# A change to a kernel

A Trainium2 kernel in Tile. Each change is traced through the code before it is run; then its result is given, and at the end why.

## The inputs

From the reference program:

~~~python
D_MODEL = 1024
BATCH = 1
SEQ = 256
DEPTH = 1
F32 = jnp.float32
MEM_LEN = 256
DIFF_HEADS = 8
DIFF_HEAD_DIM = 64
DIFF_V_DIM = 2 * DIFF_HEAD_DIM
ROPE_THETA = 500000.0
ROT_DIM = DIFF_HEAD_DIM // 4
Q_BLOCK = 128
GDN_HEADS = 8
GDN_HEAD_DIM = 128
CONV_WIDTH = 4
CHUNK = 64
MEM_HEADS = 4
MEM_HEAD_DIM = D_MODEL // MEM_HEADS
N_EXPERTS = 32
TOP_K = 4
EXPERT_FF = D_MODEL
SWIGLU_LIMIT = 7.0
SWIGLU_ALPHA = 1.702
EXPERT_BLOCK = 128
DEEPNORM_ALPHA = (2 * DEPTH) ** 0.25
DEEPNORM_BETA = (8 * DEPTH) ** -0.25
DIFF_QK_W = DIFF_HEADS * 2 * DIFF_HEAD_DIM
DIFF_V_W = DIFF_HEADS * DIFF_V_DIM
GDN_W = GDN_HEADS * GDN_HEAD_DIM
IN_SPLITS = (DIFF_QK_W, DIFF_QK_W, DIFF_V_W, GDN_W, GDN_W, GDN_W, GDN_W,
             GDN_HEADS, GDN_HEADS, D_MODEL, D_MODEL)
IN_PROJ_W = 3 * DIFF_QK_W + 4 * GDN_W + 2 * GDN_HEADS + 2 * D_MODEL
kernel_name = "hybrid_diffattn_gdn_moe_deepnorm"
~~~

The reference program's inputs, by name, type and shape:

~~~text
x: float32 [1, 256, 1024]
mem: float32 [1, 256, 1024]
positions: int32 [1, 256]
w_in: float32 [1, 1024, 9232]
diff_lambda_q1: float32 [1, 64]
diff_lambda_k1: float32 [1, 64]
diff_lambda_q2: float32 [1, 64]
diff_lambda_k2: float32 [1, 64]
diff_subln_g: float32 [1, 128]
w_diff_o: float32 [1, 1024, 1024]
gdn_conv_w: float32 [1, 4, 3072]
gdn_A_log: float32 [1, 8]
gdn_dt_bias: float32 [1, 8]
gdn_norm_g: float32 [1, 128]
w_gdn_o: float32 [1, 1024, 1024]
w_mix_o: float32 [1, 1024, 1024]
ln1_g: float32 [1, 1024]
ln1_b: float32 [1, 1024]
w_cq: float32 [1, 1024, 1024]
w_ck: float32 [1, 1024, 1024]
w_cv: float32 [1, 1024, 1024]
w_co: float32 [1, 1024, 1024]
ln2_g: float32 [1, 1024]
ln2_b: float32 [1, 1024]
w_router: float32 [1, 1024, 32]
b_router: float32 [1, 32]
w_exp_in: float32 [1, 32, 1024, 2048]
b_exp_in: float32 [1, 32, 2048]
w_exp_out: float32 [1, 32, 1024, 1024]
b_exp_out: float32 [1, 32, 1024]
ln3_g: float32 [1, 1024]
ln3_b: float32 [1, 1024]
~~~

## The kernel

This version passes the check below. Parts that the changes do not touch are left out, as marked.

~~~python
import math
from contextlib import ExitStack
import numpy as np
import concourse.bacc as bacc
import concourse.bass as bass
import concourse.tile as tile
from concourse import mybir
from concourse.bass_utils import run_bass_kernel_spmd
from concourse.masks import make_identity
from concourse._compat import with_exitstack
F32 = mybir.dt.float32
F32R = mybir.dt.float32r
BF16 = mybir.dt.bfloat16
I32 = mybir.dt.int32
U32 = mybir.dt.uint32
AF = mybir.ActivationFunctionType
OP = mybir.AluOpType
AX = mybir.AxisListType
P = 128
D = 1024
T = 256
NT = T // P
KT = D // P
E = 32
CAP = 64
HD = 8
NB = (2, 3, 3)
NRING = (3, 3, 3)
NG = 2
NS = 2
PX = 17
ALPHA = 2.0 ** 0.25
LAMBDA_INIT = 0.8 - 0.6 * math.exp(0.0)
NEG = -1.0e30
BIG = 3.0e38
ROPE_THETA = 500000.0
ROT = 16
DQ, DK, DV, GQ, GK, GV, GZ, GB, GA, GTA, GTB = (
    0, 1024, 2048, 3072, 4096, 5120, 6144, 7168, 7176, 7184, 8208)
@with_exitstack
def layer_kernel(ctx, tc, a, out, dbg=None):
    nc = tc.nc
    dbg = dbg or {}
    def probe(name, src):
        if name in dbg:
            nc.sync.dma_start(dbg[name], src)
    PSUM = bass.MemoryType.PSUM
    left, right = ExitStack(), ExitStack()
    def pool(stack, name, bufs=1, side="left"):
        return stack.enter_context(tc.tile_pool(name=name, bufs=bufs, side=side, reuse_waits="tile"))
    stP = ExitStack()
    pg = stP.enter_context(tc.tile_pool(name="pg", bufs=NB[0], space=PSUM, reuse_waits="tile"))
    pj = stP.enter_context(tc.tile_pool(name="pj", bufs=NB[1], space=PSUM, reuse_waits="tile"))
    pp = stP.enter_context(tc.tile_pool(name="pp", bufs=NB[2], space=PSUM, reuse_waits="tile"))
    keep = pool(ctx, "keep")
    ring = pool(ctx, "ring", bufs=NRING[0])
    def gbank(name):
        return pg.tile([P, 512], F32, tag="pg", name=name)
    def jbank(name):
        return pj.tile([P, 512], F32, tag="pj", name=name)
    def bank(name):
        return pp.tile([P, 512], F32, tag="pp", name=name)
    def v4(ps):
        return ps.rearrange("p (u c) -> p u c", u=4)
    def v2(ps, n=2):
        return ps.rearrange("p (u c) -> p u c", u=2)
# ... lines 67 to 75 left out
    def wchunk(view, name, parts=1):
        w = ring.tile([P, 8, 512], F32, tag="ring", name=name)
        n = 512 // parts
        for c in range(0, 512, n):
            nc.sync.dma_start(w[:, :, c:c + n], view[:, :, c:c + n])
        return w
    def sq(name, half):
        return a[name][0].rearrange("(k p) n -> p k n", p=P)[:, :, half * 512:half * 512 + 512]
    def split_load(dst, src, name):
        h, l = dst
        raw = ring.tile([P, KT, T], F32, tag="ring", name=name + "raw")
# ... lines 87 to 96 left out
    def hl_tile(p, tag, name):
        t = p.tile([P, 2, 8, T], F32R, tag=tag, name=name)
        return t[:, 0], t[:, 1]
    feat = wk.tile([P, 8 * 16 + 96 + 2], F32, name="feat")
    convw = feat[:, 128:224].rearrange("p (b w) -> p b w", w=4)
    gng, slg = feat[:, 224:225], feat[:, 225:226]
    rows = tp.tile([P, 16 + 256], F32, tag="u", name="rows")
    alog, dtb = rows[:, 0:8], rows[:, 8:16]
    lamv = rows[:, 16:272].rearrange("p (i d) -> p i d", i=4)
    posi = wk.tile([P, NT], I32, name="posi")
# ... lines 107 to 111 left out
    upper = wk.tile([P, P], F32, name="upper")
    nc.sync.dma_start(upper, a["masks"][:, 0:P])
    msk = mk.tile([P, 2 * P + 7 * 32], F32, name="msk")
    nc.sync.dma_start(msk, a["masks"][:, P:])
    ident = keep.tile([P, P], F32, name="ident")
    make_identity(nc, ident)
    iota_s = keep.tile([P, CAP], F32, name="iota_s")
    nc.gpsimd.iota(iota_s, pattern=[[1, CAP]], base=1, channel_multiplier=0,
                   allow_small_or_imprecise_dtypes=True)
    lgx = wk.tile([P, NT, E + 4], F32, name="lgx")
    m8 = wk.tile([P, NT, 8], F32, name="m8")
    Mk = wk.tile([P, NT, E], BF16, name="Mk")
    rest = wk.tile([P, NT, E + 4], F32, name="rest")
    nm = wk.tile([P, NT], F32, name="nm")
    s4 = keep.tile([P, NT], F32, name="s4")
    ones = wk.tile([P, P], F32, name="ones")
    nc.gpsimd.memset(ones, 1.0)
    def rsqrt(p, v, n, tag, steps=3):
        h = p.tile([P, n], I32, tag=tag + "h", name=tag + "h")
        nc.vector.tensor_scalar(h, v.bitcast(I32), 1, None, op0=OP.arith_shift_right)
        s = p.tile([P, n], I32, tag=tag + "s", name=tag + "s")
        nc.vector.tensor_scalar(s, h, -1.0, float(0x5F3759DF), op0=OP.mult, op1=OP.add)
        y = s.bitcast(F32)
        t = p.tile([P, n], F32, tag=tag + "t", name=tag + "t")
        r = p.tile([P, n], F32, tag=tag + "r", name=tag + "r")
        for _ in range(steps):
# ... lines 138 to 142 left out
    def rsqrt_cols(p, v, n, tag, steps=3, between=None):
        h = p.tile([P, n], I32, tag=tag + "h", name=tag + "h")
        nc.vector.tensor_scalar(h, v.bitcast(I32), 1, None, op0=OP.arith_shift_right)
        s = p.tile([P, n], I32, tag=tag + "s", name=tag + "s")
        nc.vector.tensor_scalar(s, h, -1.0, float(0x5F3759DF), op0=OP.mult, op1=OP.add)
        nh = p.tile([P, n], F32, tag=tag + "v", name=tag + "v")
        nc.vector.tensor_scalar(nh, v, -0.5, None, op0=OP.mult)
        y = s.bitcast(F32)
        t = p.tile([P, n], F32, tag=tag + "t", name=tag + "t")
        r = p.tile([P, n], F32, tag=tag + "r", name=tag + "r")
# ... lines 153 to 167 left out
    abT = tp.tile([P, T], F32, tag="th", name="abT")
# ... lines 169 to 172 left out
    ab = wk.tile([P, NT, 16], F32, name="ab")
# ... lines 174 to 176 left out
    def split(raw, shape, name):
        h = hl.tile(shape, F32R, tag="wh", name=name + "h")
        l = hl.tile(shape, F32R, tag="wl", name=name + "l")
        nc.scalar.activation(h, raw, AF.Copy)
        nc.vector.tensor_tensor(l, raw, h, op=OP.subtract)
        return h, l
    def proj_fm(ps, src, w, cb, name):
        nk = KT // 2
        for q in range(2):
            h, l = split(w[:, q * nk:(q + 1) * nk, cb * P:(cb + 1) * P], [P, nk, P], f"{name}{cb}_{q}")
            for kk in range(nk):
                k = q * nk + kk
                nc.tensor.matmul(ps, h[:, kk, :], src[0][:, k, :], start=k == 0, stop=False)
                nc.tensor.matmul(ps, h[:, kk, :], src[1][:, k, :], start=False, stop=False)
                nc.tensor.matmul(ps, l[:, kk, :], src[0][:, k, :], start=False, stop=k == KT - 1)
# ... lines 192 to 195 left out
        def products(t, k, h, l):
            ts, ps = slice(t * P, (t + 1) * P), pss[t][:, :n]
            nc.tensor.matmul(ps, src[0][:, k, ts], h, start=k == 0, stop=False)
            nc.tensor.matmul(ps, src[0][:, k, ts], l, start=False, stop=False)
            nc.tensor.matmul(ps, src[1][:, k, ts], h, start=False, stop=k == KT - 1)
# ... lines 201 to 214 left out
    def fm_chunk(src, view, name, half, done):
        w = wchunk(view, f"w_{name}{half}")
        def part(pr):
            ps = jbank(f"ps_{name}{half}{pr}")
            for j in range(2):
                proj_fm(ps[:, j * T:(j + 1) * T], src, w, pr * 2 + j, f"w{name}{half}")
            j0 = half * 4 + pr * 2
            done(slice(j0, j0 + 2), v2(ps))
        return [lambda: part(0), lambda: part(1)]
    def fm_pairs(src, view, name, done):
        for half in range(2):
            for part in fm_chunk(src, view(half), name, half, done):
                part()
    def gate_chunk(c):
        i, half = c // 2, c % 2
        return fm_chunk(xT, w_in[14 + c], f"gt{i}", half, lambda js, ps: nc.scalar.activation(
            gates[i][:, js, :], ps, AF.Tanh, scale=0.5))
    goT = hl_tile(A0, "goT", "goT")
    gates = [A0.tile([P, 8, T], F32, tag=f"gate{i}", name=f"gate{i}") for i in range(2)]
# ... lines 234 to 236 left out
    def split_evac(dst, hs, ts, ps, scale, name):
        h, l = dst[0][:, hs, ts], dst[1][:, hs, ts]
        nc.scalar.activation(h, ps, AF.Copy, scale=scale)
        nc.vector.scalar_tensor_tensor(l, ps, scale, h, op0=OP.mult, op1=OP.subtract)
    B32 = [slice(32 * b, 32 * b + 32) for b in range(4)]
    def cmask(i):
        return msk[:, None, 2 * P + 32 * i:2 * P + 32 * i + 32].to_broadcast([P, 4, 32])
    def c4(ps):
        return ps[:, 0:128].rearrange("p (u c) -> p u c", u=4)
    def turn(dst, src):
        nc.vector.transpose(dst.rearrange("p u c -> p (u c)"), src.rearrange("p u c -> p (u c)"))
    def diag(ps, l, r):
        for u in range(4):
            for b in range(4):
                nc.tensor.matmul(ps[B32[b], u * 32:u * 32 + 32], l[B32[b], u, :], r[B32[b], u, :],
                                 start=True, stop=True, tile_position=(32 * b, 32 * b))
    units = [(hl_, c) for hl_ in range(2) for c in range(2)]
    marks = []
    def gdn_proj(g, extra=()):
        res = []
        ws = [ws0.pop() if ws0 else wchunk(w_in[2 * g], f"w_g{g}0"), wchunk(w_in[2 * g + 1], f"w_g{g}1")]
        for i in range(3):
            dst = gp.tile([P, 2, T], F32, tag="qkv"[i] + "T", bufs=2, name=f"{'qkv'[i]}T{g}")
            u = tp.tile([P, 2, T], F32, tag="u", name=f"u{g}{i}")
# ... lines 261 to 272 left out
            th = tp.tile([P, 2, T], F32, tag="th", name=f"th{g}{i}")
# ... lines 274 to 278 left out
        zs = gp.tile([P, NT, 2 * P], F32, tag="zs", bufs=2, name=f"zs{g}")
# ... lines 280 to 285 left out
    def gdn_chain(g, QT, KTt, VT, zs):
        H = [2 * g, 2 * g + 1]
        Hs = slice(2 * g, 2 * g + 2)
        ps_n = gbank(f"ps_n{g}")
        for i, src in enumerate((QT, KTt)):
            s2 = tp.tile([P, 2, T], F32, tag="th", name=f"s2_{i}{g}")
# ... lines 292 to 296 left out
        sn = gp.tile([P, 4, P], F32, tag="vw", name=f"sn{g}").rearrange("p u c -> p (u c)")[:, 0:T]
# ... lines 298 to 301 left out
        ss = gp.tile([P, 2, NT, 2], F32, tag="ss", name=f"ss{g}")
# ... lines 303 to 309 left out
        bk = gp.tile([P, NT, 2], F32, tag="bk", name=f"bk{g}")
        nc.vector.tensor_tensor(bk, beta[:, :, Hs], rk, op=OP.mult)
        bk2 = gp.tile([P, NT, 2], F32, tag="bk2", name=f"bk2{g}")
        nc.vector.tensor_tensor(bk2, bk, rk, op=OP.mult)
        nbkg = gp.tile([P, 2], F32, tag="nbkg", name=f"nbkg{g}")
# ... lines 315 to 321 left out
        qkT = gp.tile([P, 4, P], F32, tag="qkT", name=f"qkT{g}")
# ... lines 323 to 328 left out
        L = gp.tile([P, 4, P], F32, tag="L", name=f"L{g}")
# ... lines 330 to 337 left out
        Lc, Rc, Tc = (gp.tile([P, 4, 32], F32, tag=n, name=f"{n}{g}") for n in ("Lc", "Rc", "Tc"))
# ... lines 339 to 348 left out
        R = gp.tile([P, 4, P], F32, tag="R", name=f"R{g}")
# ... lines 350 to 353 left out
        kx = gp.tile([P, 4, P], F32, tag="kx", name=f"kx{g}")
# ... lines 355 to 360 left out
        vb = gp.tile([P, 4, P], F32, tag="vb", name=f"vb{g}")
# ... lines 362 to 369 left out
        for n in range(4):
            p1 = gbank(f"p1_{g}_{n}")
            diag(p1, Lc, Rc)
            W = gp.tile([P, 4, 32], F32, tag="W", name=f"W{g}_{n}")
# ... lines 374 to 385 left out
        W = gp.tile([P, 4, 32], F32, tag="W", name=f"W{g}_4")
# ... lines 387 to 400 left out
        T6 = gp.tile([P, 4, 64], F32, tag="T6", name=f"T6{g}")[0:64]
# ... lines 402 to 404 left out
        W6 = gp.tile([P, 4, 64], F32, tag="W6", name=f"W6{g}")[0:64]
# ... lines 406 to 410 left out
        go = gp.tile([P, NT, 2, P], F32, tag="go", name=f"go{g}")
# ... lines 412 to 417 left out
        vw = gp.tile([P, 4, P], F32, tag="vw", name=f"vw{g}")
# ... lines 419 to 425 left out
        S = gp.tile([P, 2, P], F32, tag="T6", name=f"S{g}")
# ... lines 427 to 436 left out
        v1 = gp.tile([P, 2, P], F32, tag="W6", name=f"v1{g}")
# ... lines 438 to 446 left out
        gss = gp.tile([P, NT, 2], F32, tag="gss", name=f"gss{g}")
        for c in range(NT):
            for hh in range(2):
                j = tp.tile([P, P], F32, tag="same", bufs=1, name=f"gj{g}{c}{hh}")
                nc.scalar.activation(j, go[:, c, hh, :], AF.Square, accum_out=gss[:, c, hh:hh + 1])
        rq2 = gp.tile([P, NT, 2], F32, tag="rq2", name=f"rq2{g}")
# ... lines 453 to 456 left out
        gsc = gp.tile([P, NT, 2], F32, tag="gsc", name=f"gsc{g}")
# ... lines 458 to 467 left out
    def diff_v(g2):
        w = wchunk(w_in[12 + g2], f"w_dv{g2}")
        dv = dp.tile([P, NT, 512], F32, tag="dv", bufs=1, name=f"dv{g2}")
        pss = proj_tm(xT, w, 0, 512, f"dv{g2}")
        for t in range(NT):
            nc.scalar.activation(dv[:, t], pss[t], AF.Copy)
        return dv
    def diff_qk(g):
        w = wchunk(w_in[8 + g], f"w_d{g}")
        dT = dp.tile([P, 4, T], F32, tag="dT", bufs=1, name=f"dT{g}")
        pss = proj_tm(xT, w, 0, 512, f"d{g}")
        for t in range(NT):
            nm = f"d{g}{t}"
            tok = dp.tile([P, 512], F32, tag="tok", name="tok" + nm)
# ... lines 482 to 486 left out
            r4 = dp.tile([P, 4, 8, 8], F32, tag="r4", bufs=1, name="r4" + nm)
# ... lines 488 to 500 left out
    def diff_attn(g, dT, dv):
        do = dp.tile([P, NT, 2, P], F32, tag="do", bufs=1, name=f"do{g}")
        dss = dp.tile([P, NT, 2], F32, tag="dss", bufs=1, name=f"dss{g}")
        for hh in range(2):
            h = 2 * g + hh
            ex = dp.tile([P, 2, 2, T], F32, tag="ex", name=f"ex{h}")
            mx = dp.tile([P, 2, 2], F32, tag="mx", name=f"mx{h}")
            se = dp.tile([P, 2, 2], F32, tag="se", name=f"se{h}")
# ... lines 509 to 535 left out
            pT = dp.tile([P, 3, P], F32, tag="pT", name=f"pT{h}")
# ... lines 537 to 542 left out
            for t in range(NT):
                j = tp.tile([P, P], F32, tag="same", bufs=1, name=f"dj{h}{t}")
# ... lines 545 to 555 left out
    with tc.issue_after(marks[1].ins), tc.issue_after(marks[0].ins):
        beta = wk.tile([P, NT, HD], F32, name="beta")
        gdec = wk.tile([P, NT, HD], F32, name="gdec")
# ... lines 559 to 561 left out
        spx = wk.tile([P, NT, HD], F32, name="spx")
        spa = wk.tile([P, NT, HD], F32, name="spa")
        spu = wk.tile([P, NT, HD], F32, name="spu")
# ... lines 565 to 582 left out
        Gc = wk.tile([P, NT, HD], F32, name="Gc")
        Gn = wk.tile([P, NT, HD], F32, name="Gn")
        eG = wk.tile([P, NT, HD], F32, name="eG")
        eGl = wk.tile([P, NT, HD], F32, name="eGl")
# ... lines 587 to 592 left out
        upperb = wk.tile([P, P], BF16, name="upperb")
        onesb = wk.tile([P, P], BF16, name="onesb")
        nc.scalar.activation(upperb, upper, AF.Copy)
        nc.scalar.activation(onesb, ones, AF.Copy)
        identb = wk.tile([P, P], BF16, name="identb")
        nc.scalar.activation(identb, ident, AF.Copy)
        addm = wk.tile([P, 2, P], BF16, name="addm")
# ... lines 600 to 602 left out
        lprod = tp.tile([P, 2, 64], F32, tag="th", name="lprod")
        nc.vector.tensor_tensor(lprod[:, 0, :], lamv[:, 0, :], lamv[:, 1, :], op=OP.mult)
        nc.vector.tensor_tensor(lprod[:, 1, :], lamv[:, 2, :], lamv[:, 3, :], op=OP.mult)
        lsum = wk.tile([P, 2], F32, name="lsum")
        nc.vector.tensor_reduce(lsum, lprod, axis=AX.X, op=OP.add)
        nc.scalar.activation(lsum, lsum, AF.Exp)
        nlam = wk.tile([P, 1], F32, name="nlam")
# ... lines 610 to 612 left out
        posf = wk.tile([P, NT], F32, name="posf")
        nc.vector.tensor_copy(posf, posi)
        invf = np.power(np.float32(ROPE_THETA), -np.arange(0, ROT, 2, dtype=np.float32) / np.float32(ROT))
        ang = wk.tile([P, NT, 8], F32, name="ang")
        for i in range(8):
            nc.vector.tensor_scalar(ang[:, :, i], posf, float(invf[i]), None, op0=OP.mult)
        rr = wk.tile([P, NT, 8], F32, name="rr")
        rn = wk.tile([P, NT, 8], F32, name="rn")
        MAGIC = 12582912.0
        TWO_PI = 2.0 * math.pi
# ... lines 623 to 633 left out
        PI_LO = 3.1415925
        nc.vector.tensor_scalar(rr, rr, PI_LO, -PI_LO, op0=OP.min, op1=OP.max)
        nc.vector.tensor_scalar(rn, rn, PI_LO, -PI_LO, op0=OP.min, op1=OP.max)
        sin = wk.tile([P, NT, 8], F32, name="sin")
        cos = wk.tile([P, NT, 8], F32, name="cos")
# ... lines 639 to 659 left out
    def load_ln(name, p, tag):
        gb = p.tile([P, 2, D], F32, tag=tag, bufs=1, name=name + "_gb")
        nc.gpsimd.dma_start(gb[:, 0], a[name + "_g"].to_broadcast([P, D]))
        nc.gpsimd.dma_start(gb[:, 1], a[name + "_b"].to_broadcast([P, D]))
        return gb
    memT = hl_tile(mp_, "memT", "memT")
    xt = mp_.tile([P, NT, D], F32, tag="xt", name="xt")
    nc.gpsimd.dma_start(xt, a["x"][0].rearrange("(t p) d -> p t d", p=P))
    wr = mp_.tile([P, KT, E], F32, name="wr")
    br = mp_.tile([P, E], F32, name="br")
    wrs = mp_.tile([P, 2, E], F32, name="wrs")
    wrb = mp_.tile([P, KT, E], F32, name="wrb")
    lsum = mp_.tile([P, E], F32, name="lsum_r")
    lshift = mp_.tile([P, E], F32, name="lshift")
    mT = hl_tile(mq_, "mT", "mT")
    mkT = mq_.tile([P, 8, T], F32, name="mkT")
    ln1 = load_ln("ln1", mq_, "ln")
    def merge_a(js, ps):
        nc.vector.scalar_tensor_tensor(gates[0][:, js, :], gates[0][:, js, :], 1.0, ps, op0=OP.add, op1=OP.mult)
    def merge_b(js, ps):
        g0, g1 = gates[0][:, js, :], gates[1][:, js, :]
        nc.vector.scalar_tensor_tensor(g1, g1, 1.0, ps, op0=OP.add, op1=OP.mult)
        nc.vector.tensor_tensor(g0, g0, g1, op=OP.add)
        split_evac(mT, js, slice(0, T), g0, 0.5, "mT")
# ... lines 684 to 688 left out
    x2 = late.tile([P, NT, D], F32, name="x2")
    acc = late.tile([P, NT, D], F32, name="acc")
    Rt = late.tile([P, 2 * NT, E], F32, name="Rt")
    posm, Gt = Rt[:, 0:NT], Rt[:, NT:2 * NT]
    cnts = late.tile([P, E], F32, name="cnts")
    ln2T = late.tile([P, KT, 2], F32, name="ln2T")
    nc.gpsimd.dma_start(ln2T, a["ln2_T"])
    def moments(p, halves, tag, early=None):
        mv = p.tile([P, NT, 2], F32, tag="ln_mv", name=tag + "_mv")
        for t in range(NT):
            nc.vector.bn_aggr(mv[:, t], halves[:, t].rearrange("p a b -> p (a b)"))
        ve = p.tile([P, NT], F32, tag="ln_ve", name=tag + "_ve")
        nc.vector.tensor_scalar(ve, mv[:, :, 1], 1e-5, None, op0=OP.add)
        rs = rsqrt_cols(p, ve, NT, "ln", between=early and (lambda: early(mv)))
        nb = p.tile([P, NT], F32, tag="ln_nb", name=tag + "_nb")
        nc.vector.scalar_tensor_tensor(nb, mv[:, :, 0], -1.0, rs, op0=OP.mult, op1=OP.mult)
        return rs, nb
    def residual(src, wname, res, dst, done=None):
        st = wk.tile([P, NT, 2, 6], F32, tag="ln_st", name=wname + "st")
# ... lines 708 to 718 left out
    def turned(src, half, done):
        for t in range(NT):
            ps = bank(f"ps_turn{t}")
            for u in range(4):
                k = half * 4 + u
                nc.tensor.transpose(ps[:, u * P:(u + 1) * P], src[:, t, k * P:(k + 1) * P], ident)
            done(slice(half * 4, half * 4 + 4), slice(t * P, (t + 1) * P), v4(ps))
# ... lines 726 to 728 left out
    def ck_chunk(half):
        return fm_chunk(memT, sq("w_ck", half), "ck", half,
                        lambda js, ps: nc.scalar.activation(mkT[:, js, :], ps, AF.Copy))
# ... lines 732 to 742 left out
    mv_ = mq_.tile([P, NT, D], F32, tag="ln", name="mv_")
# ... lines 744 to 753 left out
    b1 = late.tile([3 * E, 2 * D], BF16, name="b1")
    sel3 = late.tile([3 * E, E], BF16, name="sel3")
    braw = ring2.tile([3 * E, 2 * D], F32, tag="ring2", name="braw")
# ... lines 757 to 780 left out
    cqT = mp_.tile([P, 8, T], F32, tag="xt", name="cqT")
    coT = hl_tile(mp_, "memT", "coT")
    def cross(h):
# ... lines 784 to 788 left out
        mx = tp.tile([P, 2], F32, tag="cmx", name=f"cmx{h}")
        se = tp.tile([P, 2], F32, tag="cse", name=f"cse{h}")
        ex = tp.tile([P, 2, T], F32, tag="u", name=f"cex{h}")
# ... lines 792 to 803 left out
        pT = tp.tile([P, 2, T], F32, tag="th", name=f"cpT{h}")
# ... lines 805 to 818 left out
    x2T = mp_.tile([P, 8, T], F32, tag="xt", name="x2T")
    ps_lg = [gbank(f"ps_lg{t}") for t in range(NT)]
    def router(half):
        turned(x2, half, lambda ks, ts, ps: nc.scalar.activation(x2T[:, ks, ts], ps, AF.Copy))
        for t in range(NT):
            for k in range(half * 4, half * 4 + 4):
                nc.tensor.matmul(ps_lg[t][:, 0:E], x2T[:, k, t * P:(t + 1) * P], wr[:, k, :], start=k == 0,
                                 stop=k == KT - 1)
    st = residual(coT, "w_co", x1, x2, router)
    def without_mean(mv):
        for t in range(NT):
            nc.vector.scalar_tensor_tensor(lgx[:, t, 0:E], lsum, mv[:, t, 0:1], ps_lg[t][:, 0:E],
                                           op0=OP.mult, op1=OP.add)
# ... lines 832 to 850 left out
    nc.tensor.matmul(ps[:, 0:E], upperb, Mk[:, 0], start=True, stop=True)
    nc.tensor.matmul(ps[:, E:2 * E], onesb, Mk[:, 0], start=True, stop=False)
    nc.tensor.matmul(ps[:, E:2 * E], upperb, Mk[:, 1], start=False, stop=True)
    nc.vector.tensor_tensor(posm, ps[:, 0:2 * E].rearrange("p (t e) -> p t e", t=NT), Mk, op=OP.mult)
    nc.tensor.matmul(ps_cnt[:, 0:E], onesb, Mk[:, 0], start=True, stop=False)
    nc.tensor.matmul(ps_cnt[:, 0:E], onesb, Mk[:, 1], start=False, stop=True)
    for t in range(NT):
        nc.scalar.activation(Gt[:, t], rest[:, t, 0:E], AF.Exp, bias=nm[:, t:t + 1], accum_out=s4[:, t:t + 1])
# ... lines 859 to 863 left out
    pg = ctx.enter_context(tc.tile_pool(name="pg2", bufs=2, space=PSUM, reuse_waits="tile"))
    pp = ctx.enter_context(tc.tile_pool(name="pp2", bufs=4, space=PSUM, reuse_waits="tile"))
    px = ctx.enter_context(tc.tile_pool(name="px2", bufs=2, space=PSUM, reuse_waits="tile"))
    stE = ExitStack()
    md = pool(stE, "md", bufs=2, side="right")
    ring3 = pool(ctx, "ring3")
    order = pool(ctx, "order")
    Rp = order.tile([P, 2 * NT, E], F32, name="Rp")
    tab_i = order.tile([1, 2 * E + 2], I32, name="tab_i")
    cnt_i, idx_i = tab_i[:, 0:E + 2], tab_i[:, E + 2:]
    RINGS = [(ring2, "ring2")] * 3 + [(ring, "ring"), (ring3, "r0"), (ring3, "r1"), (ring, "ring"), (ring, "ring"),
                                      (ring3, "r2"), (ring3, "r3")]
    nslot, last = [0], [None]
    def slot(shape, name):
        p, tag = RINGS[nslot[0] % len(RINGS)]
        nslot[0] += 1
        return p.tile(shape, F32, tag=tag, name=name)
    def fetch(dst, view):
        with tc.issue_after(last[0].ins) if last[0] and nslot[0] <= len(RINGS) else ExitStack():
            last[0] = nc.sync.dma_start(dst, view)
    def echunk(shape, view, name, parts=1):
        w = slot(shape, name)
        n = shape[1] // parts
        for k in range(0, shape[1], n):
            fetch(w[:, k:k + n], view[:, k:k + n])
        return w
    w1v = a["w_exp_in"][0].rearrange("e (c k p) n -> e c p k n", k=2, p=P)
    w2v = a["w_exp_out"][0].rearrange("e (c k p) n -> e c p k n", k=4, p=P)
    def of(v, e):
        return v[e] if isinstance(e, int) else v[bass.ds(e, 1)].rearrange("o c p k n -> (o c) p k n")
    def w1_views(e):
        return [([P, 2, 2 * D], of(w1v, e)[c]) for c in range(4)]
    def w2_views(e):
        return [([P, 4, D], of(w2v, e)[c]) for c in range(2)]
    BRANCH = (mybir.EngineType.PE, mybir.EngineType.DVE, mybir.EngineType.Activation)
    class Main:
        n, J, W = CAP, 2, 512
        def gate(self, name):
            return gbank(name)
        def bank(self, name):
            return bank(name)
        def tile(self, name):
            return md.tile([P, self.W], F32, tag="h", bufs=3, name=name)
    class Extra(Main):
        n, J, W = 32, 4, 256
        def gate(self, name):
            return px.tile([P, 512], F32, tag="px", name=name)
        bank = gate
        def tile(self, name):
            return md.tile([P, self.W], F32, tag="hx", bufs=3, name=name)
    main, extra = Main(), Extra()
    def gather(v, xg, oh, n, name, ks=(0, KT)):
        per = min(ks[1] - ks[0], 512 // n)
        for k0 in range(*ks, per):
# ... lines 918 to 922 left out
            for k in range(k0, k0 + per):
                sl = ps[:, (k - k0) * n:(k - k0 + 1) * n]
                if k % 2:
                    nc.vector.tensor_scalar(xg[:, k], sl, ln2T[:, k, 0:1], ln2T[:, k, 1:2], op0=OP.mult, op1=OP.add)
                else:
                    nc.scalar.activation(xg[:, k], sl, AF.Identity, scale=ln2T[:, k, 0:1], bias=ln2T[:, k, 1:2])
    def expert_in(v, sel, xg, chunks, nm, after=None):
        n, W = v.n, v.W
        ps2 = v.gate("pgt" + nm), v.gate("pup" + nm)
        sel = sel.to_broadcast([3 * E, n])
        for i, ps in enumerate(ps2):
            for j in range(v.J):
                nc.tensor.matmul(ps[j * n:(j + 1) * n, :W], sel, b1[:, i * D + j * W:i * D + (j + 1) * W],
                                 start=True, stop=False)
        for c, w in enumerate(chunks):
            for i, ps in enumerate(ps2):
                for kk in range(2):
                    for j in range(v.J):
                        nc.tensor.matmul(ps[j * n:(j + 1) * n, :W], xg[:, 2 * c + kk, :],
                                         w[:, kk, i * D + j * W:i * D + (j + 1) * W],
                                         start=False, stop=c == 3 and kk == 1)
            if after and c == 0:
                after()
        return ps2
    def expert_act(v, ps2, at, nm):
        expert_turn(v, expert_swiglu(v, ps2, nm), at, nm)
    def expert_swiglu(v, ps2, nm):
        W = v.W
        pgt, pup = ps2[0][:, :W], ps2[1][:, :W]
        hg, th, hu = v.tile("hg" + nm), v.tile("th" + nm), v.tile("hu" + nm)
        nc.vector.tensor_scalar(hg, pgt, 7.0, None, op0=OP.min)
        nc.scalar.activation(th, hg, AF.Tanh, scale=0.851)
        nc.vector.scalar_tensor_tensor(hg, th, 1.0, hg, op0=OP.add, op1=OP.mult)
        nc.vector.tensor_scalar(hu, pup, 7.0, -7.0, op0=OP.min, op1=OP.max)
        nc.vector.scalar_tensor_tensor(hu, hu, 1.0, hg, op0=OP.add, op1=OP.mult)
        return hu
    def expert_turn(v, hu, at, nm):
        W = v.W
        pt = v.bank("pt" + nm)
        for u in range(W // P):
            nc.tensor.transpose(pt[:, u * P:(u + 1) * P], hu[:, u * P:(u + 1) * P], ident)
        nc.scalar.activation(at, pt[:, :W], AF.Copy, scale=0.5)
    def expert_out(v, at, w2, swap, nm):
        n, J, W = v.n, v.J, v.W
        U = W // P
        at = at.rearrange("p (u c) -> p u c", c=P)
        py = v.bank("py" + nm)
# ... lines 970 to 978 left out
    def final(t, half, alloc):
        finals[t, half] = ps = alloc(f"pc{t}{half}_last")
        nc.tensor.matmul(ps, ident, acc[:, t, half * 512:half * 512 + 512], start=True, stop=False)
    def add_out(v, ct, y, rows, t, cols, nm):
        if finals:
            ps = finals[t, cols.start // 512]
            nc.tensor.matmul(ps[:, cols.start % 512:cols.start % 512 + cols.stop - cols.start],
                             ct[rows, t * P:(t + 1) * P], y[rows], start=False, stop=v is main)
            return
        pc = v.bank(f"pc{t}" + nm)[:, :cols.stop - cols.start]
        nc.tensor.matmul(pc, ct[rows, t * P:(t + 1) * P], y[rows], start=True, stop=True)
        nc.vector.tensor_tensor(acc[:, t, cols], acc[:, t, cols], pc, op=OP.add)
    def gate_rows(v, og, ct, nm):
        ps = v.bank("pct" + nm)
        for t in range(NT):
            nc.tensor.transpose(ps[:, t * P:(t + 1) * P], og[:, t], ident)
        nc.vector.tensor_copy(ct, ps[:, :T])
    def extra_in(pos, gate, sel, w1, base, at, ct, nm):
        n, J, W = extra.n, extra.J, extra.W
        U = W // P
        oh = md.tile([P, NT, n], F32, tag="ohx", bufs=1, name="oh" + nm)
        og = extra.tile("og" + nm)
        og4 = og.rearrange("p (t j n) -> p t j n", t=NT, j=J)
        xg = md.tile([P, KT, n], F32, tag="xgx", bufs=1, name="xg" + nm)
        nc.vector.scalar_tensor_tensor(oh, pos.to_broadcast([P, NT, n]), -float(base),
                                       iota_s[:, None, 0:n].to_broadcast([P, NT, n]), op0=OP.add, op1=OP.is_equal)
        for t in range(NT):
            nc.vector.tensor_tensor(og4[:, t], oh[:, t, None, :].to_broadcast([P, J, n]),
                                    gate[:, t, :, None].to_broadcast([P, J, n]), op=OP.mult)
        ps = extra.bank("xs" + nm)[:, :W]
        for t in range(NT):
            for j in range(J):
                nc.tensor.matmul(ps[j * n:(j + 1) * n], oh[:, t, :], x2[:, t, j * W:(j + 1) * W],
                                 start=t == 0, stop=t == NT - 1)
        xs = extra.tile("xs" + nm)
        nc.scalar.activation(xs, ps, AF.Copy)
        ps = extra.bank("xt" + nm)
        for u in range(U):
            nc.tensor.transpose(ps[:, u * P:(u + 1) * P], xs[:, u * P:(u + 1) * P], ident)
        gb = [ln2T[:, :, i].rearrange("p (j u) -> p j u", u=U)[:, :, :, None].to_broadcast([P, J, U, n])
              for i in range(2)]
        xv = xg.rearrange("p (j u) n -> p j u n", u=U)
        nc.vector.tensor_tensor(xv, ps[:, :W].rearrange("p (u j n) -> p j u n", u=U, j=J), gb[0], op=OP.mult)
        nc.vector.tensor_tensor(xv, xv, gb[1], op=OP.add)
        gate_rows(extra, og.rearrange("p (t s) -> p t s", t=NT), ct, nm)
        ps2 = expert_in(extra, sel, xg, w1, nm)
        expert_act(extra, ps2, at, nm)
    def extra_out(at, ct, w2, nm):
        extra_add(expert_out(extra, at, w2, False, nm), ct, nm)
    def extra_add(py, ct, nm):
        n, J, W = extra.n, extra.J, extra.W
        y = extra.tile("y" + nm)
        nc.scalar.activation(y, py, AF.Copy)
        for t in range(NT):
            for j in range(J):
                add_out(extra, ct, y, slice(j * n, (j + 1) * n), t, slice(j * W, (j + 1) * W), nm)
    def extra_tiles(nm):
        return (md.tile([P, 256], F32, tag="atx", bufs=1, name="at" + nm),
                md.tile([P, T], F32, tag="ctx", bufs=1, name="ct" + nm))
    def columns(e):
        es = slice(e, e + 1)
        return Rp[:, 0:NT, es], Rp[:, NT:2 * NT, es], sel3p[:, es]
    def overflow_in(e, cnt, w1, w2):
        state = extra_tiles(f"x{e}")
        with tc.If(cnt > CAP):
            with tc.If(cnt > CAP + 32):
                for base in range(CAP + 32, T, 32):
                    nm = f"x{e}_{base}"
                    extra_in(*columns(e), w1, base, *state, nm)
                    extra_out(*state, w2, nm)
            extra_in(*columns(e), w1, CAP, *state, f"x{e}")
        return state
    def overflow_others():
        pool = [mybir.EngineType.Pool]
        most = nc.values_load(cnt_i[0:1, E + 1:E + 2])
        with tc.If(most > CAP):
            with tc.For_i(0, E) as i:
                here = bass.ds(i, 1)
                cnt = nc.values_load(cnt_i[0:1, here])
                with tc.If(cnt > CAP):
                    idx = nc.values_load(idx_i[0:1, here], engines=pool, min_val=0, max_val=E - 1)
                    own = md.tile([P, 2 * NT, 1], F32, tag="own", bufs=1, name="own")
                    sel = md.tile([3 * E, 1], BF16, tag="ownsel", bufs=1, name="ownsel")
                    nc.vector.tensor_copy(own, Rp[:, 0:2 * NT, here])
                    nc.vector.tensor_copy(sel, sel3p[:, here])
                    def again(nm, shape, view):
                        w = ring3.tile(shape, F32, tag="r3", name="again" + nm)
                        nc.gpsimd.dma_start(w, view)
                        return w
                    def block(base):
                        nm = f"z{base}"
                        state = extra_tiles(nm)
                        extra_in(own[:, 0:NT], own[:, NT:], sel, (again(nm, s, w) for s, w in w1_views(idx)), base,
                                 *state, nm)
                        py = expert_out(extra, state[0], (again(nm, s, w) for s, w in w2_views(idx)), False, nm)
                        extra_add(py, state[1], nm)
                    block(CAP)
                    with tc.If(cnt > CAP + 32):
                        for base in range(CAP + 32, T, 32):
                            block(base)
    def overflow_out(e, cnt, state, w2):
        with tc.If(cnt > CAP):
            extra_out(*state, w2, f"x{e}")
    def prepare(pr):
        e = 2 * pr
        by = Rp if pr else Rt
        oh = md.tile([P, NT, 2, CAP], F32, tag="oh2", bufs=1, name=f"oh{pr}")
        og = md.tile([P, NT, 3, CAP], F32, tag="og2", bufs=1, name=f"og{pr}")
        for t in range(NT):
            nc.vector.tensor_tensor(oh[:, t], by[:, t, e:e + 2, None].to_broadcast([P, 2, CAP]),
                                    iota_s[:, None, :].to_broadcast([P, 2, CAP]), op=OP.is_equal)
        xg = md.tile([P, KT, 2 * CAP], F32, tag="xg", bufs=1, name=f"xg{pr}")
        if pr == 0:
            nc.vector.reciprocal(s4, s4)
            for t in range(NT):
                nc.scalar.activation(Gt[:, t], Gt[:, t], AF.Copy, scale=s4[:, t:t + 1])
        part = lambda *ks: gather(main, xg, oh.rearrange("p t n s -> p t (n s)"), 2 * CAP, f"xg{pr}", ks)
        rest = None
        if pr:
            part(0, KT)
        else:
            part(0, 2)
            rest = lambda: (part(2, 4), part(4, KT))
        for t in range(NT):
            nc.vector.tensor_tensor(og[:, t, 0:2], oh[:, t], by[:, NT + t, e:e + 2, None].to_broadcast([P, 2, CAP]),
                                    op=OP.mult)
            nc.vector.tensor_copy(og[:, t, 2], og[:, t, 0])
        return xg, og, rest
    nxt = prepare(0)
    room = main.tile("swap").rearrange("p (n e) -> p n e", e=E)
    mark, key, few, tmp = room[:, 0:2], room[:, 2], room[:, 3:5], room[:, 5:9]
    kmax, was = room[:, 9, 0:1], room[:, 9, 1:5]
    def swap(dst, src):
        np_, n = src.shape[0:2]
        mb = [mark[:np_, i:i + 1].to_broadcast([np_, n, E]) for i in range(2)]
        nc.vector.tensor_tensor(tmp[:np_, 0:n], src, mb[0], op=OP.mult)
        nc.vector.tensor_reduce(was[:np_, 0:n], tmp[:np_, 0:n], axis=AX.X, op=OP.add)
        nc.vector.tensor_tensor(tmp[:np_, 0:n], mb[0], src[:, :, PX:PX + 1].to_broadcast([np_, n, E]), op=OP.mult)
        nc.vector.tensor_tensor(dst, src, mb[1], op=OP.mult)
        nc.vector.tensor_tensor(dst, dst, tmp[:np_, 0:n], op=OP.add)
        nc.vector.tensor_copy(dst[:, :, PX:PX + 1], was[:np_, 0:n, None])
    sel3p = order.tile([3 * E, E], BF16, name="sel3p")
    nc.gpsimd.iota(few[:, 0], pattern=[[1, E]], base=0, channel_multiplier=0, allow_small_or_imprecise_dtypes=True)
    nc.gpsimd.iota(key, pattern=[[-1, E]], base=E - 1, channel_multiplier=0, allow_small_or_imprecise_dtypes=True)
    nc.gpsimd.memset(key[:, 0:NS], -BIG)
    nc.vector.scalar_tensor_tensor(key, cnts, float(E), key, op0=OP.mult, op1=OP.add)
    nc.vector.tensor_copy(few[:, 1], cnts)
    nc.vector.tensor_reduce(kmax, key, axis=AX.X, op=OP.max)
    nc.vector.tensor_scalar(mark[:, 0], key, kmax, None, op0=OP.is_equal)
    nc.vector.tensor_scalar(mark[:, 1], mark[:, 0], -1.0, 1.0, op0=OP.mult, op1=OP.add)
    swap(Rp, Rt)
    swap(sel3p[:, None, :], sel3[:, None, :])
    swap(few[0:1], few[0:1])
    nc.vector.tensor_copy(idx_i, few[0:1, 0])
    nc.vector.tensor_copy(cnt_i[0:1, E:E + 1], few[0:1, 1, PX:PX + 1])
    nc.vector.memset(few[0:1, 1, PX:PX + 1], 0.0)
    nc.vector.tensor_copy(cnt_i[0:1, 0:E], few[0:1, 1])
    nc.vector.tensor_reduce(kmax[0:1], few[0:1, 1], axis=AX.X, op=OP.max)
    nc.vector.tensor_copy(cnt_i[0:1, E + 1:E + 2], kmax[0:1])
    def acc_load():
        gb = slot([P, 3, D], "ln2_b2")
        fetch(gb[:, 0], a["ln2_g"].to_broadcast([P, D]))
        fetch(gb[:, 1], a["ln2_b"].to_broadcast([P, D]))
        ln2, b2 = gb[:, 0:2], gb[:E, 2]
        fetch(b2, a["b_exp_out"][0])
        return ln2, b2
    def acc_start(ln2, b2):
# ... lines 1146 to 1148 left out
        gT = main.tile("gT")[:E, :T]
# ... lines 1150 to 1158 left out
    for pr in range(E // 2):
        xg, og, rest = nxt
        Y = [md.tile([P, 512], F32, tag=f"Y{i}", bufs=1, name=f"Y{i}_{pr}") for i in range(2)]
        for i in range(2):
            e = 2 * pr + i
            w1 = []
            ex = e if e < NS else nc.values_load(idx_i[0:1, e:e + 1], engines=[mybir.EngineType.SP], min_val=0,
                                                 max_val=E - 1)
            for c, (sh, view) in enumerate(w1_views(ex)):
                w1.append(echunk(sh, view, f"w1_{e}_{c}"))
                if e == 1 and c == 0:
                    acc_start(*acc_load())
            w2 = [echunk(sh, view, f"w2_{e}_{c}", 4 if e == E - 1 and c else 1)
                  for c, (sh, view) in enumerate(w2_views(ex))]
            nm = f"{e}"
            cnt = nc.values_load(cnt_i[0:1, E:E + 1], engines=BRANCH) if e == PX else None
            if e == E - 1:
                for t, half in ((0, 0), (0, 1), (1, 0)):
                    final(t, half, bank)
            ps2 = expert_in(main, (sel3 if e < NS else sel3p)[:, e:e + 1], xg[:, :, i * CAP:(i + 1) * CAP], w1, nm, rest if e == 0 else None)
            hu = expert_swiglu(main, ps2, nm)
            if e == E - 1:
                final(1, 1, gbank)
            at = main.tile("at" + nm)
            state = overflow_in(e, cnt, w1, w2) if e == PX else None
            with tc.issue_after(nc.cur_bb.bb.instructions[-1]) if e == PX else ExitStack():
                expert_turn(main, hu, at, nm)
            if i == 0:
                cts = [md.tile([P, T], F32, tag=f"ct{j}", bufs=1, name=f"ct{j}_{pr}") for j in range(2)]
                for j in range(2):
                    gate_rows(main, og[:, :, j:j + 2].rearrange("p t a s -> p t (a s)"), cts[j], f"{pr}_{j}")
            py = expert_out(main, at, w2, i == 1, nm)
            for j in range(2):
                rows = slice(j * CAP, (j + 1) * CAP)
                nc.scalar.activation(Y[j ^ i][rows, :], py[rows, :], AF.Copy)
            if i == 1:
                if pr + 1 < E // 2:
                    nxt = prepare(pr + 1)
            if e == PX:
                overflow_out(e, cnt, state, w2)
        for t in range(NT):
            for half in range(2):
                add_out(main, cts[half], Y[half], slice(0, P), t, slice(half * 512, half * 512 + 512), f"{half}_{pr}")
        if pr == PX // 2:
            overflow_others()
    ln3 = slot([P, 2, D], "ln3")
    nc.sync.dma_start(ln3[:, 0], a["ln3_g"].to_broadcast([P, D]))
    nc.sync.dma_start(ln3[:, 1], a["ln3_b"].to_broadcast([P, D]))
    st = md.tile([P, NT, 2, 6], F32, tag="ln_st", bufs=1, name="ln3st")
    for t in range(NT):
        for half in range(2):
            nc.vector.bn_stats(st[:, t, half], finals[t, half])
    rs, nb = moments(md, st, "ln3")
    for t in range(NT):
        for half in range(2):
            hs = slice(half * 512, half * 512 + 512)
            y = acc[:, t, hs]
            nc.scalar.activation(y, finals[t, half], AF.Identity, scale=rs[:, t:t + 1], bias=nb[:, t:t + 1])
            nc.vector.tensor_tensor(y, y, ln3[:, 0, hs], op=OP.mult)
            nc.vector.tensor_tensor(y, y, ln3[:, 1, hs], op=OP.add)
            nc.sync.dma_start(out[0, t * P:(t + 1) * P, hs], y)
    stE.close()
def masks():
    p, f = np.arange(P)[:, None], np.arange(P)[None]
    q, c = p % 32, np.arange(32)[None]
    def level(s):
        return (q // (2 * s) == c // (2 * s)) & (q // s % 2 == 0) & (c // s % 2 == 1)
    low1 = (q // 2 == c // 2) & (q % 2 == 1) & (c % 2 == 0)
    parts = [f >= p, f < p, f > p, q == c, -1 * level(1), -1 * low1] + [level(s) for s in (2, 4, 8, 16)]
    return np.ascontiguousarray(np.concatenate([np.asarray(m, np.float32) for m in parts], 1))
_PLAIN = ["x", "positions", "w_diff_o", "w_gdn_o", "w_mix_o", "ln1_g", "ln1_b", "w_cq", "w_ck", "w_cv", "w_co",
          "ln2_g", "ln2_b", "w_router", "b_router", "w_exp_in", "b_exp_in", "w_exp_out", "b_exp_out", "ln3_g",
          "ln3_b"]
def layout(inputs):
    arr = {n: np.ascontiguousarray(inputs[n]) for n in _PLAIN}
# ... lines 1234 to 1256 left out
def build(arr, dbg_shapes=None):
    nc = bacc.Bacc("TRN2", target_bir_lowering=False, num_devices=1)
    a = {n: nc.dram_tensor(f"in_{n}_dram", v.shape, mybir.dt.from_np(v.dtype), kind="ExternalInput").ap()
         for n, v in arr.items()}
    out = nc.dram_tensor("out_0_dram", (1, T, D), F32, kind="ExternalOutput").ap()
    dbg = {n: nc.dram_tensor(f"dbg_{n}", s, F32, kind="ExternalOutput").ap()
           for n, s in (dbg_shapes or {}).items()}
    with tile.TileContext(nc) as tc:
        layer_kernel(tc, a, out, dbg)
    return nc
def kernel(**inputs):
    arr = layout(inputs)
    nc = build(arr)
    r = run_bass_kernel_spmd(nc, [{f"in_{n}_dram": v for n, v in arr.items()}], core_ids=[0])
    return r.results[0]["out_0_dram"]
~~~

## The check

Each version is built for the chip and then run in the instruction-level simulator with its race detector on. The run must end, and the outputs must be finite and agree with the reference within bounds. A version can fail by a data race, a semaphore race, a deadlock, NaN or inf, wrong values, a read of memory that it has not written, or a refusal by the build. The simulator fills memory that was never written with NaN and refuses most reads of bytes that still belong to an earlier tile. Tile gives a tile its slot at its first write; tiles of one tag take their slots in the order in which the code first writes them, while other ready work may be reordered; a deadlock over slots is found when the kernel is built. The race detector takes semaphore waits and drains, with what follows from them, as order. Queue order serves between TensorE's matmuls and transposes, except in the row-tile case below; on another engine it does not order a compute instruction's write after an earlier compute instruction's read, whatever the distance. It also counts as data races, when nothing orders them, two engines on one PSUM bank and 32-partition quadrant, reads included; two matmuls from different row tiles of one tiling mode into one bank and quadrant; and two Pool instructions in which different Q7 cores both read or both write the same 16 partitions, the cores being counted from each operand's start partition. A wait on an engine's compute instruction covers its earlier compute instructions. Most reads of SBUF or PSUM bytes last written under another tensor's name are refused, padding included.

## Change 1, to the kernel above

~~~diff
--- before.py
+++ after.py
@@ -869,8 +869,8 @@
     ring3 = pool(ctx, "ring3")
     order = pool(ctx, "order")
     Rp = order.tile([P, 2 * NT, E], F32, name="Rp")
-    tab_i = order.tile([1, 2 * E + 2], I32, name="tab_i")
-    cnt_i, idx_i = tab_i[:, 0:E + 2], tab_i[:, E + 2:]
+    tab_i = order.tile([1, 2 * E + 1], I32, name="tab_i")
+    cnt_i, idx_i = tab_i[:, 0:E + 1], tab_i[:, E + 1:]
     RINGS = [(ring2, "ring2")] * 3 + [(ring, "ring"), (ring3, "r0"), (ring3, "r1"), (ring, "ring"), (ring, "ring"),
                                       (ring3, "r2"), (ring3, "r3")]
     nslot, last = [0], [None]
@@ -895,7 +895,6 @@
         return [([P, 2, 2 * D], of(w1v, e)[c]) for c in range(4)]
     def w2_views(e):
         return [([P, 4, D], of(w2v, e)[c]) for c in range(2)]
-    BRANCH = (mybir.EngineType.PE, mybir.EngineType.DVE, mybir.EngineType.Activation)
     class Main:
         n, J, W = CAP, 2, 512
         def gate(self, name):
@@ -1038,20 +1037,16 @@
     def columns(e):
         es = slice(e, e + 1)
         return Rp[:, 0:NT, es], Rp[:, NT:2 * NT, es], sel3p[:, es]
-    def overflow_in(e, cnt, w1, w2):
+    def overflow_in(e, w1):
         state = extra_tiles(f"x{e}")
-        with tc.If(cnt > CAP):
-            with tc.If(cnt > CAP + 32):
-                for base in range(CAP + 32, T, 32):
-                    nm = f"x{e}_{base}"
-                    extra_in(*columns(e), w1, base, *state, nm)
-                    extra_out(*state, w2, nm)
-            extra_in(*columns(e), w1, CAP, *state, f"x{e}")
+        extra_in(*columns(e), w1, CAP, *state, f"x{e}")
         return state
     def overflow_others():
         pool = [mybir.EngineType.Pool]
-        most = nc.values_load(cnt_i[0:1, E + 1:E + 2])
-        with tc.If(most > CAP):
+        nc.vector.scalar_tensor_tensor(Rp[:, 0:NT, PX], Rp[:, 0:NT, PX], float(CAP + 32), Rp[:, 0:NT, PX],
+                                       op0=OP.is_gt, op1=OP.mult)
+        most = nc.values_load(cnt_i[0:1, E:E + 1])
+        with tc.If(most > CAP, preferred_fallthrough_block=False):
             with tc.For_i(0, E) as i:
                 here = bass.ds(i, 1)
                 cnt = nc.values_load(cnt_i[0:1, here])
@@ -1062,7 +1057,8 @@
                     nc.vector.tensor_copy(own, Rp[:, 0:2 * NT, here])
                     nc.vector.tensor_copy(sel, sel3p[:, here])
                     def again(nm, shape, view):
-                        w = ring3.tile(shape, F32, tag="r3", name="again" + nm)
+                        p, tag = RINGS[(nslot[0] - 7) % len(RINGS)]
+                        w = p.tile(shape, F32, tag=tag, name="again" + nm)
                         nc.gpsimd.dma_start(w, view)
                         return w
                     def block(base):
@@ -1076,9 +1072,6 @@
                     with tc.If(cnt > CAP + 32):
                         for base in range(CAP + 32, T, 32):
                             block(base)
-    def overflow_out(e, cnt, state, w2):
-        with tc.If(cnt > CAP):
-            extra_out(*state, w2, f"x{e}")
     def prepare(pr):
         e = 2 * pr
         by = Rp if pr else Rt
@@ -1130,11 +1123,11 @@
     swap(sel3p[:, None, :], sel3[:, None, :])
     swap(few[0:1], few[0:1])
     nc.vector.tensor_copy(idx_i, few[0:1, 0])
-    nc.vector.tensor_copy(cnt_i[0:1, E:E + 1], few[0:1, 1, PX:PX + 1])
-    nc.vector.memset(few[0:1, 1, PX:PX + 1], 0.0)
+    own = few[0:1, 1, PX:PX + 1]
+    nc.vector.scalar_tensor_tensor(own, own, float(CAP + 32), own, op0=OP.is_gt, op1=OP.mult)
     nc.vector.tensor_copy(cnt_i[0:1, 0:E], few[0:1, 1])
     nc.vector.tensor_reduce(kmax[0:1], few[0:1, 1], axis=AX.X, op=OP.max)
-    nc.vector.tensor_copy(cnt_i[0:1, E + 1:E + 2], kmax[0:1])
+    nc.vector.tensor_copy(cnt_i[0:1, E:E + 1], kmax[0:1])
     def acc_load():
         gb = slot([P, 3, D], "ln2_b2")
         fetch(gb[:, 0], a["ln2_g"].to_broadcast([P, D]))
@@ -1171,8 +1164,11 @@
             w2 = [echunk(sh, view, f"w2_{e}_{c}", 4 if e == E - 1 and c else 1)
                   for c, (sh, view) in enumerate(w2_views(ex))]
             nm = f"{e}"
-            cnt = nc.values_load(cnt_i[0:1, E:E + 1], engines=BRANCH) if e == PX else None
             if e == E - 1:
+                ln3 = slot([P, 2, D], "ln3")
+                nc.sync.dma_start(ln3[:, 0], a["ln3_g"].to_broadcast([P, D]))
+                nc.sync.dma_start(ln3[:, 1], a["ln3_b"].to_broadcast([P, D]))
+                overflow_others()
                 for t, half in ((0, 0), (0, 1), (1, 0)):
                     final(t, half, bank)
             ps2 = expert_in(main, (sel3 if e < NS else sel3p)[:, e:e + 1], xg[:, :, i * CAP:(i + 1) * CAP], w1, nm, rest if e == 0 else None)
@@ -1180,9 +1176,8 @@
             if e == E - 1:
                 final(1, 1, gbank)
             at = main.tile("at" + nm)
-            state = overflow_in(e, cnt, w1, w2) if e == PX else None
-            with tc.issue_after(nc.cur_bb.bb.instructions[-1]) if e == PX else ExitStack():
-                expert_turn(main, hu, at, nm)
+            state = overflow_in(e, w1) if e == PX else None
+            expert_turn(main, hu, at, nm)
             if i == 0:
                 cts = [md.tile([P, T], F32, tag=f"ct{j}", bufs=1, name=f"ct{j}_{pr}") for j in range(2)]
                 for j in range(2):
@@ -1195,15 +1190,10 @@
                 if pr + 1 < E // 2:
                     nxt = prepare(pr + 1)
             if e == PX:
-                overflow_out(e, cnt, state, w2)
+                extra_out(*state, w2, f"x{e}")
         for t in range(NT):
             for half in range(2):
                 add_out(main, cts[half], Y[half], slice(0, P), t, slice(half * 512, half * 512 + 512), f"{half}_{pr}")
-        if pr == PX // 2:
-            overflow_others()
-    ln3 = slot([P, 2, D], "ln3")
-    nc.sync.dma_start(ln3[:, 0], a["ln3_g"].to_broadcast([P, D]))
-    nc.sync.dma_start(ln3[:, 1], a["ln3_b"].to_broadcast([P, D]))
     st = md.tile([P, NT, 2, 6], F32, tag="ln_st", bufs=1, name="ln3st")
     for t in range(NT):
         for half in range(2):
~~~

### Trace

1. Hunks in order.
   - `tab_i` shrinks from 66 to 65 int32. `cnt_i` is 33 wide and `idx_i` starts at 33.
   - `BRANCH` goes.
   - `overflow_in` loses both Ifs and always runs one `extra_in` at base 64. It touches tags `ohx`, `xgx`, `hx`, `atx`, `ctx` and PSUM tag `px`.
   - `overflow_others` gains an in-place write of `Rp[:, 0:NT, PX]`, loads `cnt_i[E]`, and passes `preferred_fallthrough_block=False`.
   - `again` takes its pool and tag from `RINGS[(nslot[0] - 7) % len(RINGS)]` instead of `r3`.
   - `overflow_out` goes.
   - The count table keeps PX's count only if it exceeds 96.
   - At e = 31, `ln3` and `overflow_others()` move ahead of the first `final`.
   - At e = 17, `expert_turn` loses its `issue_after`, and `extra_out` is unconditional.
   - The two old call sites after the loop body go.

2. Table bounds. `idx_i = tab_i[:, E + 1:]` is columns 33 to 64, which is 32 entries, and `nc.vector.tensor_copy(idx_i, few[0:1, 0])` fills all of them. `cnt_i[0:1, 0:E]` and `cnt_i[0:1, E:E + 1]` fill columns 0 to 32. Every `values_load` reads columns 0 to 64, so each is written first, and the old `E + 1` entry has no reader left.

3. Which tokens does PX process, and how often? `own` becomes `(own > 96) * own`.
   - Count 50: the entry is 0, so the loop skips PX. `extra_in` at e = 17 compares `pos - 64` (at most -14) with iota 1..32. No match, so `ct` is zero and the addition is 0 times a finite `y`.
   - Count 80: the entry is 0 and the unconditional block serves positions 65 to 80.
   - Count 130: the entry stays 130. The loop runs `block(CAP)` and then bases 96 to 224. Would positions 65 to 96 count twice? The new statement leaves `(pos > 96) * pos`, so those positions are 0 there and `block(CAP)` finds no match: 97 - 64 = 33 is past 32. Base 96 takes 97 to 128 and base 128 takes 129 and 130. Each token is counted once.

4. Does clearing part of `Rp` harm another reader? `prepare(8)` reads columns 16 and 17 and is issued during pair 7. `columns(17)` is read during e = 17. The clearing comes at e = 31, after both in the code, and `prepare(15)` reads columns 30 and 31 only. On VectorE a later write after an earlier read needs a wait, and Tile tracks WAR through its access history and supplies it. The loop's `Rp[:, 0:2 * NT, here]` comes after the write as an ordinary RAW dependency. The in-place operation is element for element over the same access pattern.

5. The name `own`. At outer scope it is a [1,1] view of `few`. In `overflow_others` it is assigned locally, so no stale closure arises. `few` was written by `swap(few[0:1], few[0:1])` before `own` is formed. PSUM does not enter here, and both operands begin at partition 0.

6. `again` and its slot. Slot numbers: six per expert plus one for `acc_load` at e = 1. Expert 31 takes 187 to 192 and `ln3` takes 193, so `nslot[0]` is 194 (the printed lines show no further `slot` call; part of `acc_start` is left out). Then (194 - 7) % 10 = 7, which is `(ring, "ring")`, with 3 buffers. Ring users are indices 3, 6 and 7 modulo 10: 183 is `w1_30_2`, 186 is `w2_30_1`, 187 is `w1_31_0`, 193 is `ln3`. `ln3` takes the buffer of 183 once expert 30's first product is done. `w1_31_0` is live until `expert_in(31)`, which comes after the If, and `ln3` is live to the end.

7. One buffer remains for every `again` tile, that of `w2_30_1`, free after `expert_out(30)`. Does the second `again` demand the buffer of `w1_31_0` by rotation, which would be a cycle? Rotation is excluded by lines the passing kernel already had: three `final` tiles hold three of the four `pp2` banks past `bn_stats`, while `pt` and then `py` of e = 31 must both use the fourth. Under rotation `py` would need a held bank whose contents depend on `py`. Slots are therefore given from those free. The `again` tiles are made lazily by a generator, so each chunk is consumed before the next is needed, and one buffer suffices. Size: [P,2,2048] and [P,4,1024] are 16 KiB per partition, equal to ring's [P,8,512].

8. Could the old tag have been kept? Irrelevant to the verdict, but `r3` would hold `w1_31_2` (189), live across the If; the new tag avoids that.

9. `finals`. `add_out` takes the accumulate branch if `finals` is non-empty. `overflow_others()` stands before the first `final(t, half, bank)`, so the loop's `add_out` still adds into `acc` through a `px` bank. `final` then reads `acc` by an identity matmul, which Tile orders after those VectorE writes. Pair 15 goes to `finals` as before, with `stop=v is main`.

10. PSUM of the now unconditional extra path. `px2` has two banks. `xs`, `xt`, `pct` are each evacuated by ScalarE or VectorE; `pgt` and `pup` take both, then `pt`. In `xs` the four column tiles `ps[j*n:(j+1)*n]` lie in different quadrants, with `start` on each quadrant's first matmul; the zero region per the Trainium skill's PSUM page is bank × written quadrant, so no tile clears another's bits. `add_out` uses row tiles at 32·j: j = 0 in one bank, j = 1 in the other, j = 2 only after VectorE has read the first. Two row tiles never meet unordered in one bank.

11. SBUF on the same path. `hx` has three buffers: `og`, `xs`, `hg`; `th` and `hu` follow after `gate_rows` and the transposes have read the first two. `at` and `ct` are written by `expert_turn` and `gate_rows` before `expert_out` and `add_out` read them. The middle of `expert_out` is left out and is not guessed at. `w1` and `w2` of e = 17 are lists and are read twice; their releases wait on the last reader.

12. PSUM at e = 31. `pg2` has two banks: `pgt` and `pup` use them, and `final(1, 1, gbank)` follows `expert_swiglu`, unchanged. The extra work before it sits wholly in `px`.

13. Control flow. `most` is loaded on all engines as before. SP's loads of expert 31 and `ln3` precede the If and, for their slots, wait only on readers of experts 29 and 30, so no engine waits on something behind the If. The meaning of the extra keyword of `tc.If` is not shown; it names a layout preference, and nothing printed suggests a refusal. The removed `issue_after` was an order of issue only; data dependencies of `expert_turn` on `hu` remain.

14. Weighing. No certain fault has been found. The riskiest new access is the `again` write into tag `ring` while `w1_31_0` and `ln3` are held; it is closed by the free buffer of `w2_30_1` and by the bank use of `final` against `py`, which shows slots come from a free pool. The double-counting risk for PX is closed by `op0=OP.is_gt, op1=OP.mult` on `Rp`. Residual doubt lies in the unseen keyword and the left-out lines. The forecast is that the version passes.

Verdict before the run: it passes the check (chance of passing: 82 in 100).

### Result

The version deadlocked.

~~~text
DeadlockException: Deadlock detected!
Tile againz64_10786 (needed by I-10713, BassTileConditionalBlock from kernel.py::1049) is waiting for a slot of tag 'ring' of pool 'ring' (bufs=3); only 1 of that tag's slots is held (by ln3_10702), but this control-flow block can't start until as many are free as its body uses.
If the tiles on a line above must be live at the same time, raise bufs= for their tag or give some of them another tag.
  line 1259, in kernel: nc = build(arr)
  line 1254, in build: with tile.TileContext(nc) as tc:
~~~

## Trying a fix

The message says the conditional block cannot start: `againz64` needs tag `ring`, bufs=3, and `ln3` holds one slot. `nslot[0]` is 194 after `ln3`, so `RINGS[(nslot[0] - 7) % len(RINGS)]` in `again` picks index 7, `ring`. The block runs as one unit and reserves slots up front; one base makes six `again` tiles, so presumably all three slots are wanted. `ln3` (193, index 3) is read only after `finals`, which need `acc` from behind the block: a cycle. The new tag in `again` sets it off. A repair needs a tag idle across the block. `r0` (index 4) last held 184, `w1_30_3`, and nothing later takes it. Moving `ln3` would still leave `w1_31_0` in `ring`; `r3` holds `w1_31_2`.

~~~diff
--- before.py
+++ after.py
@@ -1058,5 +1058,5 @@
                     nc.vector.tensor_copy(sel, sel3p[:, here])
                     def again(nm, shape, view):
-                        p, tag = RINGS[(nslot[0] - 7) % len(RINGS)]
+                        p, tag = RINGS[nslot[0] % len(RINGS)]
                         w = p.tile(shape, F32, tag=tag, name="again" + nm)
                         nc.gpsimd.dma_start(w, view)
~~~

Index 194 % 10 is 4, `r0` of `ring3`, one buffer of 16 KiB per partition, the size of each `again` tile. Expert 30 releases it before the block, so the block's need of one slot can be met while `ln3` stays in `ring`. The generator takes chunks one at a time, as with the single-buffer `r3` before. No space is added. The main risk is a second fault behind this one, in the unconditional extra path or left-out lines. Chance of passing: 83 in 100.

The patched version passed the check.

The run confirms that a tag idle across the block ends the deadlock; the patched version was not run on a chip. The patch cures the fault for the check. It gives up the chance of holding several `again` chunks at once. "Moving `ln3` would still leave `w1_31_0` in `ring`" is false: the message shows `ring` held by `ln3` alone, so `w1_31_0` had been released. No run tested moving `ln3`. That `r3` holds `w1_31_2` across the block rests on the same assumption about `expert_in(31)`; no run tested `r3` either.

## Why change 1 failed

The deciding rule is the message's: a control-flow block "can't start until as many are free as its body uses". With one of three slots held, two are free and do not suffice, so the body's demand is all three, though the message does not print that number. In the passing kernel `again` used the one-slot tag `r3`, and `ln3` was allocated after the block.

On a chip. The build stops while the instructions are being ordered, so no program exists and nothing reaches a chip.

The trace in hindsight. Step 7 went wrong: "each chunk is consumed before the next is needed, and one buffer suffices". It treated the tiles inside `tc.If` as if they were allocated one at a time like straight-line code, and never asked what the block as a whole must have free before it starts.

Step 6 had the conflict on paper, with `again` and `ln3` both on `ring` and `ln3` "live to the end". Step 7 argued it away from PSUM banks, a different pool with no control-flow block asking for it.

Step 13's "no engine waits on something behind the If" missed the reverse: the block itself waits on `ln3`, whose readers stand behind it. Step 14 then named this very access as closed. Step 7's "One buffer remains" was false as well: `w1_31_0`, first written before `ln3`, had already been released, so two slots were free, which still did not meet the block's demand. Step 6's "live until `expert_in(31)`, which comes after the If" took code order for the order of issue: those matmuls need nothing from the block and could be placed before it. Step 8's "live across the If" rests on the same assumption. The patched version gives the block a one-slot tag that nothing holds across it.

To carry over. When tiles allocated inside a control-flow block move to another tag, count the slots its body uses of that tag against those still held by tiles allocated before the block whose last readers must wait for the block. A reader that only stands later in the code, and needs nothing from the block, can be placed before it and free its slot. Reuse one at a time inside the body does not lower that demand to one.
